# A change to a kernel

A Trainium2 kernel in Tile. Each change is traced through the code before it is run; then its result is given, and at the end why.

## The inputs

From the reference program:

~~~python
D_MODEL = 2048
BATCH = 1
SEQ = 512
DEPTH = 1
CHUNK = 64
D_MIX = D_MODEL
SSM_DIM = D_MIX // 4
SSM_GROUP_CH = 16
SSM_GROUPS = SSM_DIM // SSM_GROUP_CH
SSM_STATE = 64
CONV_DIM = D_MIX // 4
CONV_WIDTH = 3
ATTN_DIM = D_MIX - SSM_DIM - CONV_DIM
HEAD_DIM = 128
N_HEADS = ATTN_DIM // HEAD_DIM
IDX_HEADS = 16
IDX_DIM = 64
TOPK_MAX = 256
Q_BLOCK = CHUNK
D_FF = 4 * D_MODEL
ROPE_THETA = 10000.0
ALPHA = (2.0 * DEPTH) ** 0.25
BETA = (8.0 * DEPTH) ** -0.25
LN_EPS = 1e-5
RMS_EPS = 1e-6
DT_MIN = 1e-3
DT_MAX = 1e-1
IN_SPLITS = (SSM_DIM,
             CONV_DIM, CONV_DIM, CONV_DIM,
             ATTN_DIM, ATTN_DIM, ATTN_DIM,
             IDX_HEADS * IDX_DIM,
             IDX_DIM,
             IDX_HEADS)
D_IN = sum(IN_SPLITS)
kernel_name = "hybrid_s5_shortconv_dsa_deepnorm_adaln"
_first_inputs = setup_inputs
_narrow_inputs = setup_inputs
~~~

The reference program's inputs, by name, type and shape:

~~~text
x: float32 [1, 512, 2048]
c: float32 [1, 2048]
w_ada: float32 [1, 2048, 12288]
b_ada: float32 [1, 12288]
w_in: float32 [1, 2048, 6224]
lam_re: float32 [1, 32, 64]
lam_im: float32 [1, 32, 64]
log_dt: float32 [1, 32]
ssm_b_re: float32 [1, 32, 64, 16]
ssm_b_im: float32 [1, 32, 64, 16]
ssm_c_re: float32 [1, 32, 16, 64]
ssm_c_im: float32 [1, 32, 16, 64]
ssm_d: float32 [1, 512]
w_glu: float32 [1, 512, 512]
b_glu: float32 [1, 512]
conv_w: float32 [1, 3, 512]
gnorm_g: float32 [1, 2048]
w_o: float32 [1, 2048, 2048]
ln1_g: float32 [1, 2048]
ln1_b: float32 [1, 2048]
w_ff1: float32 [1, 2048, 8192]
w_ff2: float32 [1, 8192, 2048]
ln2_g: float32 [1, 2048]
ln2_b: float32 [1, 2048]
~~~

## The kernel

This version passes the check below. Parts that the changes do not touch are left out, as marked.

~~~python
import math
from contextlib import ExitStack
import numpy as np
import concourse.bass as bass
import concourse.tile as tile
from concourse import mybir
from concourse._compat import with_exitstack
F32 = mybir.dt.float32
F32R = mybir.dt.float32r
AF = mybir.ActivationFunctionType
OP = mybir.AluOpType
PSUM = bass.MemoryType.PSUM
SEQ, D, NT, KT = 512, 2048, 4, 16
ALPHA = 2.0 ** 0.25
LN_EPS, RMS_EPS = 1e-5, 1e-6
NH, HD = 8, 128
IH = 16
TOPK = 128
KGROUPS = ((0, 2), (2, 6), (6, 10), (10, 16))
PRIO = dict(cols=40000, ada_bias=4000, mod=4000, kw=4000, first=4000, evac=1000, values=300, att=600, mixer=150,
            wo=5000, ln1=150, ff1=3000, ff2=4000, tx=2000, ln2=150, index=-100, topk=60, rope=600, ssm0=600, ssm=300, glu=150,
            w_load0=4000, w_load1=300, w_load2=1500, w_load3=2500, w_split0=5000, w_split1=1000, w_split2=1500,
            w_split3=4000, ada_load0=4000, ada_load1=4000, ada_load2=1500, ada_load3=1000, ada0=5000, ada1=300,
            ada2=150, ada3=5000)
PUMP = dict(start=0, keys=2, values=0, conv=1, wo=1.5)
BIG = 1e30
TWO_PI = 2.0 * math.pi
PI_LO = float(np.nextafter(np.float32(math.pi), np.float32(0)))
C1 = 6.28125
C2 = TWO_PI - C1
MAGIC = 12582912.0
LN2_HI = 0.693359375
LN2_LO = math.log(2.0) - LN2_HI
COLS = {}
# ... lines 35 to 40 left out
NCOLS = _o
@with_exitstack
def trunk_kernel(ctx, tc, A, out):
    nc = tc.nc
    V, S, G, T = nc.vector, nc.scalar, nc.gpsimd, nc.tensor
    def act(o, i, f=AF.Copy, **kw):
        S.activation(o, i, f, **kw)
    def tt(o, a, b, op):
        V.tensor_tensor(o, a, b, op=op)
    def stt(o, a, s, b, op0, op1):
        V.scalar_tensor_tensor(o, a, s, b, op0=op0, op1=op1)
    def ts(o, a, s1, s2, op0, op1=None):
        if op1 is None:
            V.tensor_scalar(o, a, s1, None, op0=op0)
        else:
            V.tensor_scalar(o, a, s1, s2, op0=op0, op1=op1)
    P = ctx.enter_context(tc.tile_pool(name="keep", bufs=1))
    stage = ctx.enter_context(tc.tile_pool(name="stage", bufs=1))
    pools = {n: ctx.enter_context(tc.tile_pool(name="ps_" + n, bufs=b, space=PSUM))
             for n, b in (("mm", 4), ("sa", 2), ("sb", 1), ("sc", 1))}
    stage_no = [0]
    def prio(name):
        if name not in PRIO:
            name += str(stage_no[0])
        return tc.high_priority(offset=PRIO[name])
    def bank(n="mm"):
        return pools[n].tile([128, 512], F32, name=n)
    cols = P.tile([128, NCOLS], F32, name="cols")
    with prio("cols"):
        nc.sync.dma_start(cols, A["cols"])
    def col(n, i=0, w=1):
        o = COLS[n][0]
        return cols[:, o + i:o + i + w]
    ident = P.tile([128, 128], F32, name="ident")
# ... lines 75 to 77 left out
    ones = P.tile([128, 128], F32, name="ones")
    G.memset(ones, 1.0)
    eps = P.tile([128, 2], F32, name="eps")
# ... lines 81 to 83 left out
    acts = actp.enter_context(tc.tile_pool(name="actp", bufs=1, side="right")).tile(
        [128, KT, 2, SEQ], F32R, name="acts")
    adap = ExitStack()
    AZ = [adap.enter_context(tc.tile_pool(name="adap", bufs=1, reuse_waits="tile", side="right"))]
    def split(h, l, src):
        act(h, src)
        tt(l, src, h.bitcast(F32), OP.subtract)
    def load(src, shape, pool=None, tag="raw", bufs=4, prio_="w_load"):
        r = (pool or stage).tile(shape, F32, name=tag, bufs=bufs)
        with prio(prio_):
            nc.sync.dma_start(r, src)
        return r
    def w_split(src, kk, n, pool=None, tag="w"):
        h = (pool or stage).tile([128, kk, n], F32R, name=tag + "h", bufs=3)
        l = (pool or stage).tile([128, kk, n], F32R, name=tag + "l", bufs=3)
        with prio("w_split"):
            split(h, l, src)
        return h, l
    def w_ks(dram, k0, k1, tick, pool, w=2):
        for a in range(k0, k1, w):
            b = min(a + w, k1)
            if w == 1:
                tick(a)
            r = load(dram[a:b].rearrange("k p n -> p k n"), [128, b - a, 512], pool, "rw")
            if w > 1:
                tick(b - a)
            h, l = w_split(r, b - a, 512)
            for j in range(a, b):
                yield j, h[:, j - a], l[:, j - a]
    bg = []
    def tick(n=1):
        for _ in range(n):
            while bg:
                try:
                    next(bg[0])
                    break
                except StopIteration:
                    bg.pop(0)
    pump, owed = [0], [0.0]
    def pump_tick():
        owed[0] += pump[0]
        tick(int(owed[0]))
        owed[0] -= int(owed[0])
    def w_quads(dram, quads):
        for q in quads:
            r = load(dram[q], [128, 4, 512])
            pump_tick()
            for hf in range(2):
                h, l = w_split(r[:, 2 * hf:2 * hf + 2], 2, 512)
                for j in range(2):
                    yield 4 * q + 2 * hf + j, h[:, j], l[:, j]
    def w_keep(dram, quads, hs, ls):
        out = []
        for i, q in enumerate(quads):
            r = load(dram[q], [128, 4, 512])
            pump_tick()
            for c in range(0, 4, 2):
                o = 4 * i + c
                with prio("w_split"):
                    split(hs[:, o:o + 2], ls[:, o:o + 2], r[:, c:c + 2])
                out += [(4 * q + c + j, hs[:, o + j], ls[:, o + j]) for j in range(2)]
        return out
    def mm3(ps, wh, wl, xh, xl, start, stop):
        T.matmul(ps, wh, xh, start=start, stop=False)
        T.matmul(ps, wl, xh, start=False, stop=False)
        T.matmul(ps, wh, xl, start=False, stop=stop)
    def mm3s(ps, wh, wl, xh, xl, start, stop):
        T.matmul(ps, wh, xh, start=start, stop=False, skip_group_check=True)
        T.matmul(ps, wl, xh, start=False, stop=False, skip_group_check=True)
        T.matmul(ps, wh, xl, start=False, stop=stop, skip_group_check=True)
    def mm3n(ps, wh, wl, xh, xl, start, stop):
        T.matmul(ps, xh, wh, start=start, stop=False)
        T.matmul(ps, xh, wl, start=False, stop=False)
        T.matmul(ps, xl, wh, start=False, stop=stop)
    def ada_acc(srcs, n, brow=None, ways=1, pool=None):
        z = (pool or AZ[0]).tile([128, ways * n], F32, name="adaz", bufs=2 if pool else 1)
# ... lines 160 to 164 left out
        for s in srcs:
# ... lines 166 to 174 left out
            yield z
    def ada_block(blk, sink, row=False):
        src = [A["adaR"][blk][:, 2 * j:2 * j + 2] for j in range(8)]
        for z in ada_acc(src, 1024, A["bR"][blk:blk + 1, :] if row else None):
            yield
        sink(z)
    def to_rows(dst):
        def sink(z):
            for j in range(2):
                ps = bank("sc")
                T.matmul(ps, ones, z[:, j * 512:(j + 1) * 512], start=True, stop=True)
                act(dst(j), ps)
        return sink
    def to_cols(dst, bias):
        def sink(z):
            ps = bank("sc")
            for j in range(8):
                T.matmul(ps[:, j:j + 1], z[:, j * 128:(j + 1) * 128], ones[:, 0:1], start=True, stop=True)
            tt(dst, ps[:, 0:8], bias, OP.add)
        return sink
    mix = ExitStack()
    Y = mix.enter_context(tc.tile_pool(name="ypool", bufs=1))
    u_t = Y.tile([128, 4, SEQ], F32, name="u_t")
    mb = [None] + [Y.tile([128, (i + 1) * 128], F32, name=f"mb{i}") for i in range(1, 4)]
    idx = ExitStack()
    IX = idx.enter_context(tc.tile_pool(name="idx", bufs=1, reuse_waits="tile", side="right"))
    qi_n = [IX.tile([128, 1024], F32, name=f"qi_n{i}") for i in range(3)]
    kiwi = IX.tile([128, SEQ], F32, name="kiwi")
    dram = ctx.enter_context(tc.tile_pool(name="spill", bufs=1, space=bass.MemoryType.DRAM))
    q_d = dram.tile([NH, 128, SEQ], F32, name="q_d")
    k_d = dram.tile([NH, 128, SEQ], F32, name="k_d")
    v_d = dram.tile([NT, 128, 1024], F32, name="v_d")
    qst = ExitStack()
    QP = qst.enter_context(tc.tile_pool(name="qpool", bufs=1, reuse_waits="tile"))
    q_t = [QP.tile([128, 4, SEQ], F32, name=f"q_t{i}") for i in range(2)]
    first = ExitStack()
    FP = first.enter_context(tc.tile_pool(name="first", bufs=2, reuse_waits="tile"))
    ready = [0]
    def start_k(k, w):
# ... lines 214 to 223 left out
        ps = bank("sc")
        mod = FP.tile([128, 2 * w], F32, name="mod")
# ... lines 226 to 229 left out
        with prio("mod"):
# ... lines 231 to 233 left out
            for j in range(w):
                xk = FP.tile([128, SEQ], F32, name="xk")
                nc.sync.dma_start(xk, A["xT"][k + j])
                hf = FP.tile([128, SEQ], F32, name="hf")
# ... lines 238 to 241 left out
    def start_all():
        k = 0
        while k < KT:
            w = 1 if k < 2 else min(4, KT - k)
            yield from start_k(k, w)
            k += w
    bg.append(start_all())
    held = [bank("sa"), bank("sa"), bank("sb")]
    def ensure(k):
        while ready[0] <= k:
            tick()
    mod2 = P.tile([128, 4, KT], F32, name="mod2")
# ... lines 254 to 258 left out
    for gi, (k0, k1) in enumerate(KGROUPS):
        n_ada = 2 * (KGROUPS[gi + 1][1] - KGROUPS[gi + 1][0]) if gi + 1 < len(KGROUPS) else PUMP["start"]
        n_w = 5 * (k1 - k0) - (k1 - k0 if gi == 0 else 0)
        done = [0, 0]
        def pace(n):
            done[0] += n
            want = min(-(-done[0] * n_ada // n_w), n_ada)
            tick(want - done[1])
            done[1] = want
# ... lines 268 to 271 left out
        first_k, last_k = k0, k1 - 1
        def evac_acc(dst, ps):
            with prio("kw"):
                if gi == 0:
                    act(dst, ps)
                else:
                    tt(dst, ps, dst, OP.add)
# ... lines 279 to 283 left out
        for k, h, l in ws:
            rb = FP.tile([128, 1, 80], F32, name="rkw")
# ... lines 286 to 319 left out
    TB = tab.enter_context(tc.tile_pool(name="tables", bufs=1, reuse_waits="tile", side="right"))
    cos_t = TB.tile([128, SEQ], F32, name="cos_t")
    sin_t = TB.tile([128, SEQ], F32, name="sin_t")
    nc.sync.dma_start(cos_t, A["rope_q"][0])
    nc.sync.dma_start(sin_t, A["rope_q"][1])
    def rope_t(dst, src):
        sw = TB.tile([128, SEQ], F32, name="sw", bufs=2)
        act(sw[0:64], src[64:128])
        act(sw[64:128], src[0:64])
        tt(dst, src, cos_t, OP.mult)
        tt(sw, sw, sin_t, OP.mult)
        tt(dst, dst, sw, OP.add)
    ix2 = ExitStack()
    IX = ix2.enter_context(tc.tile_pool(name="idx2", bufs=1, reuse_waits="tile", side="right"))
    with prio("index"):
        cni = IX.tile([128, 3, 64], F32, name="cni")
        sni = IX.tile([128, 3, 64], F32, name="sni")
        nc.sync.dma_start(cni, A["rope_i"][0])
        nc.sync.dma_start(sni, A["rope_i"][1])
        ck = IX.tile([128, SEQ], F32, name="ck")
        nc.sync.dma_start(ck[0:64], A["rope_k"][0])
        nc.sync.dma_start(ck[64:128], A["rope_k"][1])
        ki_t = IX.tile([128, SEQ], F32, name="ki_t")
# ... lines 343 to 348 left out
        ks = IX.tile([128, 2, SEQ], F32R, name="ks")
        split(ks[0:64, 0], ks[0:64, 1], ki_t[0:64])
        act(ks[64:128], ks[0:64])
        wi_n = IX.tile([128, 3, 16], F32, name="wi_n")
        ps = bank("sa")
# ... lines 354 to 356 left out
        for t in range(3):
            nk = (t + 2) * 128
            qn = qi_n[t].rearrange("p (h d) -> p h d", h=IH)
            rot = IX.tile([128, IH, 64], F32, name="rot")
# ... lines 361 to 365 left out
            qs = IX.tile([128, 8, 2, 128], F32R, name="qs")
# ... lines 367 to 378 left out
            for h in range(IH):
# ... lines 380 to 382 left out
                r = IX.tile([128, SEQ], F32, name="relu", bufs=2)
# ... lines 384 to 388 left out
            with prio("topk"):
                V.memset(sc[0:64, nk - 64:nk], -2e38)
                for i in range(TOPK // 8):
                    m8 = IX.tile([128, 8], F32, name="m8", bufs=2)
# ... lines 393 to 401 left out
    def proj_t(dram, evac, quads=(0, 1, 2, 3), banks=None):
        banks = banks or [bank() for _ in range(4)]
        for i, (k, h, l) in enumerate(w_quads(dram, quads)):
            for m in range(4):
                mm3(banks[m], h[:, m * 128:(m + 1) * 128], l[:, m * 128:(m + 1) * 128],
                    acts[:, k, 0], acts[:, k, 1], i == 0, i == KT - 1)
        with prio("evac"):
            for m in range(4):
                evac(m, banks[m])
    def key_evac(m, ps):
        kt = TB.tile([128, SEQ], F32, name="kt", bufs=2)
        rope_t(kt, ps)
        nc.sync.dma_start(k_d[4 * b + m], kt)
# ... lines 415 to 420 left out
    def rms_rows(pool, acc, n_, b):
        ps = bank(b)
        for t in range(NT):
            T.matmul(ps[:, t:t + 1], acc[:, t * 128:(t + 1) * 128], ones[:, 0:1], start=True, stop=True)
        rs = pool.tile([128, NT], F32, name="st", bufs=4)
        act(rs, ps[:, 0:NT], AF.Sqrt, scale=1.0 / n_, bias=eps[:, 0:1])
        V.reciprocal(rs, rs)
        ps = bank(b)
        for t in range(NT):
            dg = pool.tile([128, 128], F32, name="dg", bufs=2)
            act(dg, ident, scale=rs[:, t:t + 1])
            T.matmul(ps[:, t * 128:(t + 1) * 128], ones, dg, start=True, stop=True)
        return ps
    def square_sum(pool, tiles, bufs=(2, 3)):
        acc = pool.tile([128, SEQ], F32, name="qh", bufs=bufs[0])
        act(acc, tiles[0], AF.Square)
        for y in tiles[1:]:
            sq = pool.tile([128, SEQ], F32, name="s", bufs=bufs[1])
            act(sq, y, AF.Square)
            tt(acc, acc, sq, OP.add)
        return acc
    ssm = ExitStack()
    SP = ssm.enter_context(tc.tile_pool(name="ssm", bufs=1, reuse_waits="tile", side="right"))
    def cmul(o, a, b, t):
        tt(t[0], a[0], b[0], OP.mult)
        tt(t[1], a[1], b[1], OP.mult)
        tt(o[0], t[0], t[1], OP.subtract)
        tt(t[0], a[0], b[1], OP.mult)
        tt(t[1], a[1], b[0], OP.mult)
        tt(o[1], t[0], t[1], OP.add)
    prm = SP.tile([128, 14, 16], F32, name="prm")
    def pv(i):
        return prm[:, i]
    nt = SP.tile([128, 16], mybir.dt.int32, name="nt")
    def exp_(o, x, t, n, m):
        ts(m, x, -87.3, None, OP.is_ge)
        ts(x, x, -87.3, 88.7, OP.max, OP.min)
        ts(n, x, 1.0 / math.log(2.0), MAGIC, OP.mult, OP.add)
        ts(n, n, MAGIC, None, OP.subtract)
        stt(x, n, -LN2_HI, x, OP.mult, OP.add)
        stt(x, n, -LN2_LO, x, OP.mult, OP.add)
        ts(t, x, 1.0 / 5040.0, None, OP.mult)
        for f in (720.0, 120.0, 24.0, 6.0, 2.0, 1.0):
            stt(t, t, 1.0 / f, x, OP.add, OP.mult)
        stt(t, t, 1.0, m, OP.add, OP.mult)
        ts(nt, n, 8388608.0, 127.0 * 8388608.0, OP.mult, OP.add)
        tt(o, t, nt.bitcast(F32), OP.mult)
    with prio("ssm0"):
# ... lines 469 to 475 left out
        ts(n, ang, 1.0 / TWO_PI, MAGIC, OP.mult, OP.add)
        ts(n, n, MAGIC, None, OP.subtract)
        stt(r, n, -C1, ang, OP.mult, OP.add)
        stt(r, n, -C2, r, OP.mult, OP.add)
        ts(r, r, PI_LO, -PI_LO, OP.min, OP.max)
        stt(t0, r, -1.0, r, OP.mult, OP.max)
        ts(t0, t0, -1.0, math.pi / 2, OP.mult, OP.add)
        act(sn, r, AF.Sin)
        act(cs, t0, AF.Sin)
        pw = SP.tile([128, 2, 16, 5], F32, name="pw")
# ... lines 486 to 492 left out
        V.reciprocal(den, den)
        ts(t0, pw[:, 0, :, 1], 1.0, None, OP.subtract)
        li1 = pw[:, 1, :, 1]
        tt(fr, t0, lr, OP.mult)
# ... lines 497 to 500 left out
        tt(t1, t0, li, OP.mult)
        tt(fi, fi, t1, OP.subtract)
        tt(fi, fi, den, OP.mult)
        def pwp(i, w=1):
            return pw[:, 0, :, i:i + w], pw[:, 1, :, i:i + w]
        tmp2 = SP.tile([128, 2, 16, 4], F32, name="tmp")
        def t2(w):
            return tmp2[:, 0, :, 0:w], tmp2[:, 1, :, 0:w]
# ... lines 509 to 511 left out
        pwr = SP.tile([128, 2, 16, 4], F32, name="pwr")
        for j in range(4):
            G.tensor_copy(pwr[:, :, :, j], pw[:, :, :, 3 - j])
        npw = SP.tile([128, 2, 16, 5], F32, name="npw")
        ts(npw, pw, -1.0, None, OP.mult)
        aj = SP.tile([128, 2, 16, 8], F32, name="aj")
        V.tensor_copy(aj[:, :, :, 0], pw[:, :, :, 4])
        def ajp(i, w=1):
            return aj[:, 0, :, i:i + w], aj[:, 1, :, i:i + w]
        def bcw(p, w):
            return tuple(x.to_broadcast([128, 16, w]) for x in p)
# ... lines 523 to 525 left out
        hs = SP.tile([128, 2, 16, 4], F32, name="hs")
# ... lines 527 to 530 left out
        ajs = SP.tile([128, 2, 16, 1], F32, name="ajs")
        hss = SP.tile([128, 2, 16, 4], F32, name="hss")
# ... lines 533 to 535 left out
        cl = SP.tile([128, 2, 4, 160], F32, name="cl")
        toep = SP.tile([128, 4, 128], F32, name="toep")
        G.memset(cl, 0.0)
        G.memset(toep, 0.0)
    def b5(x, s):
        return x.rearrange("p a (s g h) -> p a s g h", s=s, g=2)
    def outer(dst, a, b, s, op):
        for g in range(2):
            rows = slice(64 * g, 64 * g + 64)
            tt(b5(dst, s)[rows, :, :, g, :], a[rows], b[rows], op)
    def vb(x, s):
        return x[:, :, None, :].to_broadcast([128, 4, s, 16])
    def ssm_in(m):
        p4 = slice(4 * m, 4 * m + 4)
        def pb(x, s):
            return x[:, p4, 0:s, None].to_broadcast([128, 4, s, 16])
        bc = SP.tile([128, 4, 4, 16], F32, name="bc")
        nc.sync.dma_start(bc, A["ssm_bc"][:, :, p4])
        uc = SP.tile([128, 4, 128], F32, name="uc", bufs=2)
# ... lines 555 to 558 left out
        tmp = SP.tile([128, 2, 4, 5, 16], F32, name="tmp")
        bb = SP.tile([128, 2, 4, 16], F32, name="bb")
        f_b = tuple(f[:, p4, None].to_broadcast([128, 4, 16]) for f in (fr, fi))
        cmul((bb[:, 0], bb[:, 1]), f_b, (bc[:, 0], bc[:, 1]), (tmp[:, 0, :, 0], tmp[:, 1, :, 0]))
        bt = SP.tile([128, 2, 4, 128], F32, name="s4", bufs=2)
# ... lines 564 to 566 left out
        tt(tb_, pb(pwr[:, 1], 4), vb(bb[:, 1], 4), OP.mult)
        outer(bt[:, 0], ta, tb_, 4, OP.subtract)
        tt(ta, pb(pwr[:, 0], 4), vb(bb[:, 1], 4), OP.mult)
        tt(tb_, pb(pwr[:, 1], 4), vb(bb[:, 0], 4), OP.mult)
        outer(bt[:, 1], ta, tb_, 4, OP.add)
        bl = SP.tile([128, 2, 4, 128], F32, name="s4", bufs=2)
        for ri in range(2):
            ps = bank("sb")
            for p in range(4):
                T.transpose(ps[:, p * 128:(p + 1) * 128], bt[:, ri, p], ident)
            act(bl[:, ri].rearrange("p a b -> p (a b)"), ps)
        return p4, bc, bb, bl, uc
    def ssm_scan(p4, bc, bb, bl, uc):
        x = SP.tile([128, 2, 4, 128], F32, name="x")
        for ri in range(2):
            ps = bank("sb")
            for p in range(4):
                T.matmul(ps[:, p * 128:(p + 1) * 128], bl[:, ri, p], uc[:, p], start=True, stop=True)
            act(x[:, ri].rearrange("p a b -> p (a b)"), ps)
        xv = x.rearrange("p r a (s j) -> p r a s j", j=8)
        def step(dst, src, c, lv, n):
            w = SP.tile([128, 2, 2, 4, n], F32, name="w")
            tt(w[:, 0], src, c[0][:, 0:1, p4, lv:lv + 1].to_broadcast([128, 2, 4, n]), OP.mult)
            tt(w[:, 1], src[:, ::-1], c[1][:, :, p4, lv:lv + 1].to_broadcast([128, 2, 4, n]), OP.mult)
            tt(dst, dst, w[:, 0], OP.add)
            tt(dst, dst, w[:, 1], OP.add)
        for j in range(1, 8):
            step(xv[:, :, :, :, j], xv[:, :, :, :, j - 1], (aj, ajs), 0, 16)
# ... lines 595 to 597 left out
        for ri in range(2):
            dst = xv[:, ri, :, 1:16, 0:7]
            for cc in range(2):
                w = SP.tile([128, 4, 15, 7], F32, name="w")
                e = xv[:, (ri + cc) % 2, :, 0:15, 7:8].to_broadcast([128, 4, 15, 7])
                tt(w, e, aj[:, cc, p4, None, 0:7].to_broadcast([128, 4, 15, 7]), OP.mult)
                tt(dst, dst, w, OP.subtract if (ri, cc) == (0, 1) else OP.add)
        return x
    def ssm_direct(p4, bc, bb):
        def pb(x, s):
            return x[:, p4, 0:s, None].to_broadcast([128, 4, s, 16])
        tmp = SP.tile([128, 2, 4, 5, 16], F32, name="tmp")
        ta, tb_ = tmp[:, 0], tmp[:, 1]
        tt(ta, pb(pw[:, 0], 5), vb(bc[:, 2], 5), OP.mult)
        tt(tb_, pb(pw[:, 1], 5), vb(bc[:, 3], 5), OP.mult)
        outer(cl[:, 0], ta, tb_, 5, OP.subtract)
        tt(ta, pb(npw[:, 1], 5), vb(bc[:, 2], 5), OP.mult)
        tt(tb_, pb(npw[:, 0], 5), vb(bc[:, 3], 5), OP.mult)
        outer(cl[:, 1], ta, tb_, 5, OP.add)
        br = SP.tile([128, 2, 4, 128], F32, name="s4", bufs=2)
        G.memset(br, 0.0)
        for ri in range(2):
            for g in range(2):
                rows = slice(64 * g, 64 * g + 64)
                act(b5(br[:, ri], 4)[rows, :, :, g, :],
                    bb[rows, ri, :, None, :].to_broadcast([64, 4, 4, 16]))
        ps = bank("sb")
        for p in range(4):
            o = ps[:, p * 128:(p + 1) * 128]
            T.matmul(o, br[:, 0, p], cl[:, 0, p, 0:128], start=True, stop=False)
            T.matmul(o, br[:, 1, p], cl[:, 1, p, 0:128], start=False, stop=True)
        psv = ps.rearrange("p (a b) -> p a b", a=4)
        for s in range(4):
            rows = slice(32 * s, 32 * s + 32)
            act(toep[rows, :, 32 * s:128], psv[rows, :, 0:128 - 32 * s])
    def ssm_out(m, uc, x):
        ps = bank("sb")
        for p in range(4):
            o = ps[:, p * 128:(p + 1) * 128]
            T.matmul(o, toep[:, p], uc[:, p], start=True, stop=False)
            T.matmul(o[:, 1:128], cl[:, 0, p, 32:160], x[:, 0, p, 0:127], start=False, stop=False)
            T.matmul(o[:, 1:128], cl[:, 1, p, 32:160], x[:, 1, p, 0:127], start=False, stop=True)
        yt = SP.tile([128, SEQ], F32, name="uc", bufs=2)
        yv = yt.rearrange("p (c s) -> p s c", s=4)
        for t in range(4):
            for p in range(4):
                act(yv[32 * p:32 * p + 32, t], ps[32 * t:32 * t + 32, p * 128:(p + 1) * 128])
        stt(u_t[:, m], u_t[:, m], col("d", m), yt, OP.mult, OP.add)
        act(u_t[:, m], u_t[:, m], AF.Gelu_apprx_tanh)
    with prio("ssm"):
# ... lines 648 to 657 left out
    GL = glu.enter_context(tc.tile_pool(name="glu", bufs=1, reuse_waits="tile", side="right"))
    with prio("glu"):
        wg = GL.tile([128, 4, 512], F32, name="wg")
        nc.sync.dma_start(wg, A["wglu"])
        sig = GL.tile([128, 4, SEQ], F32, name="sig")
        for m in range(4):
            ps = bank("sb")
            for k in range(4):
                T.matmul(ps, wg[:, k, m * 128:(m + 1) * 128], u_t[:, k], start=(k == 0), stop=(k == 3))
# ... lines 667 to 669 left out
        ps = rms_rows(GL, square_sum(GL, [u_t[:, m] for m in range(4)], (1, 1)), 512, "sb")
        for m in range(4):
            stt(u_t[:, m], u_t[:, m], col("gn", m), ps, OP.mult, OP.mult)
    vp = ExitStack()
    VP = vp.enter_context(tc.tile_pool(name="vpool", bufs=3, reuse_waits="tile"))
    pump[0] = PUMP["values"]
    for b in range(2):
        banks = [bank() for _ in range(NT)]
        for k, h, l in w_quads(A["wv"][b], range(4)):
            for t in range(NT):
                tk = slice(t * 128, (t + 1) * 128)
                mm3n(banks[t], h, l, acts[:, k, 0, tk], acts[:, k, 1, tk], k == 0, k == KT - 1)
        for t in range(NT):
          with prio("values"):
            ve = VP.tile([128, 512], F32, name="ve")
# ... lines 685 to 687 left out
    AT = mix.enter_context(tc.tile_pool(name="att", bufs=1, reuse_waits="tile"))
    y_d = dram.tile([NH, 128, SEQ], F32, name="y_d")
    mb0 = AT.tile([128, 128], F32, name="mb0")
    G.memset(mb0, 0.0)
    G.memset(mb0[0:64, 64:128], -BIG)
    mb[0] = mb0
    scale = HD ** -0.5
    sqa = AT.tile([128, SEQ], F32, name="sqa")
    with prio("att"):
        for h in range(NH):
            qh = AT.tile([128, SEQ], F32, name="qh", bufs=2)
            kh = AT.tile([128, SEQ], F32, name="kh")
            vh = AT.tile([128, NT, 128], F32, name="vh")
# ... lines 701 to 703 left out
            pt = [AT.tile([128, SEQ - 128 * j], F32, name=f"pt{j}") for j in range(NT)]
            for t in range(NT):
                nk = (t + 1) * 128
                ps = bank("sa")
                T.matmul(ps[:, 0:nk], qh[:, t * 128:(t + 1) * 128], kh[:, 0:nk], start=True, stop=True)
                s = AT.tile([128, SEQ], F32, name="s", bufs=3)
                st = AT.tile([128, 4], F32, name="st", bufs=4)
                V.tensor_tensor_reduce(s[:, 0:nk], ps[:, 0:nk], mb[t], -scale, 3e38, OP.add, OP.min, st[:, 0:1])
                act(s[:, 0:nk], s[:, 0:nk], AF.Exp, scale=-1.0, bias=st[:, 0:1], accum_out=st[:, 1:2])
                V.reciprocal(st[:, 2:3], st[:, 1:2])
                act(s[:, 0:nk], s[:, 0:nk], scale=st[:, 2:3])
                pb_ = bank("sa")
                for j in range(t + 1):
                    T.transpose(pb_[:, j * 128:(j + 1) * 128], s[:, j * 128:(j + 1) * 128], ident)
                for j in range(t + 1):
                    act(pt[j][:, (t - j) * 128:(t - j + 1) * 128], pb_[:, j * 128:(j + 1) * 128])
            po = bank("sa")
            for j in range(NT):
                T.matmul(po[:, j * 128:], vh[:, j], pt[j], start=(j == 0), stop=(j == NT - 1))
# ... lines 723 to 726 left out
            else:
                sq = AT.tile([128, SEQ], F32, name="s", bufs=3)
                act(sq, qh, AF.Square)
                tt(sqa, sqa, sq, OP.add)
    rsa = AT.tile([128, SEQ], F32, name="rsa")
    act(rsa, rms_rows(AT, sqa, 1024, "sa"))
    pump[0] = PUMP["conv"]
    CV = mix.enter_context(tc.tile_pool(name="conv", bufs=1, reuse_waits="tile"))
    z_t = CV.tile([128, 4, SEQ], F32, name="z_t")
    proj_t(A["wconv"][0], lambda m, ps: act(z_t[:, m], ps))
    def conv_h(m, ps):
        tt(z_t[:, m], ps, z_t[:, m], OP.mult)
    def conv_b(m, ps):
        y = CV.tile([128, SEQ], F32, name="cy")
        act(y, z_t[:, m], scale=col("cw", 3 * m + 2))
        stt(y[:, 1:], z_t[:, m, 0:SEQ - 1], col("cw", 3 * m + 1), y[:, 1:], OP.mult, OP.add)
        stt(y[:, 2:], z_t[:, m, 0:SEQ - 2], col("cw", 3 * m), y[:, 2:], OP.mult, OP.add)
        tt(z_t[:, m], ps, y, OP.mult)
    proj_t(A["wconv"][1], conv_h)
    korder = (0, 2, 3, 1)
    proj_t(A["wconv"][2], conv_b, korder)
    with prio("mixer"):
        for k in range(4):
            split(acts[:, k, 0], acts[:, k, 1], u_t[:, k])
        for h in range(NH):
            yh = AT.tile([128, SEQ], F32, name="s", bufs=3)
            nc.sync.dma_start(yh, y_d[h])
            stt(yh, yh, col("gn", 8 + h), rsa, OP.mult, OP.mult)
            split(acts[:, 8 + h, 0], acts[:, 8 + h, 1], yh)
        ps = rms_rows(AT, square_sum(AT, [z_t[:, m] for m in range(4)]), 512, "sa")
        for m in range(4):
            stt(z_t[:, m], z_t[:, m], col("gn", 4 + m), ps, OP.mult, OP.mult)
            split(acts[:, 4 + m, 0], acts[:, 4 + m, 1], z_t[:, m])
    glu.close()
    mix.close()
    stats = P.tile([128, NT, 4, 6], F32, name="stats")
    mv = P.tile([128, NT, 4], F32, name="mv")
    res = ExitStack()
    R = res.enter_context(tc.tile_pool(name="resid", bufs=1, reuse_waits="tile"))
    r1 = R.tile([128, NT, D], F32, name="r1")
    wo = ExitStack()
    WO = wo.enter_context(tc.tile_pool(name="wo", bufs=2, reuse_waits="tile"))
    def g1_tile(j):
        g1s.append(WO.tile([128, 512], F32, name="g1", bufs=3))
        return g1s[-1]
    pump[0] = PUMP["wo"]
    stage_no[0] = 2
    g1_jobs = [ada_block(j, to_rows(g1_tile), True) for j in range(2)]
    bg.extend([g1_jobs[0], mod_jobs[3], g1_jobs[1]])
    xwh = WO.tile([128, 8, 512], F32R, name="xwh", bufs=1)
    xwl = WO.tile([128, 8, 512], F32R, name="xwl", bufs=1)
    for nb in range(4):
        banks = [bank() for _ in range(NT)]
        last = nb == 3
        def part(t, i, k, h, l):
            tk = slice(t * 128, (t + 1) * 128)
            mm3n(banks[t], h, l, acts[:, k, 0, tk], acts[:, k, 1, tk], i == 0, i == KT - 1)
        for i, w in enumerate(w_quads(A["wo"][nb], korder[:2] if last else korder)):
            for t in range(NT):
                part(t, i, *w)
# ... lines 787 to 793 left out
        for t in range(NT):
          with prio("wo"):
            o = r1[:, t, nb * 512:(nb + 1) * 512]
            xr = WO.tile([128, 512], F32, name="xr", bufs=2)
            nc.sync.dma_start(xr, A["x"][t * 128:(t + 1) * 128, nb * 512:(nb + 1) * 512])
            tt(o, banks[t], g1s[nb], OP.mult)
            stt(o, xr, ALPHA, o, OP.mult, OP.add)
            V.bn_stats(out=stats[:, t, nb], in_=o)
    ts(mod2[:, 0], mod2[:, 0], 1.0, None, OP.add)
# ... lines 803 to 805 left out
    def ln_scalars(t):
        V.bn_aggr(out=mv[:, t, 0:2], in_=stats[:, t].rearrange("p a b -> p (a b)"))
        act(mv[:, t, 2:3], mv[:, t, 1:2], AF.Sqrt, bias=eps[:, 1:2])
        V.reciprocal(mv[:, t, 2:3], mv[:, t, 2:3])
        stt(mv[:, t, 3:4], mv[:, t, 0:1], -1.0, mv[:, t, 2:3], OP.mult, OP.mult)
    stage_no[0] = 3
    hx_d = dram.tile([128, KT, SEQ], F32, name="hx_d")
    xn_d = dram.tile([NT, 128, D], F32, name="xn_d")
    h_d = dram.tile([16, 128, 4, SEQ], F32, name="h_d")
    ff1_w = w_quads(A["wff1"][0], range(4))
    ff1_first = [next(ff1_w) for _ in range(6)]
    with prio("ln1"):
        for t in range(NT):
            ln_scalars(t)
            act(r1[:, t], r1[:, t], AF.Identity, scale=mv[:, t, 2:3], bias=mv[:, t, 3:4])
            tk = slice(t * 128, (t + 1) * 128)
            for kq in range(4):
                ps = bank(("sa", "sb")[kq % 2])
                for j in range(4):
                    k = 4 * kq + j
                    T.transpose(ps[:, j * 128:(j + 1) * 128], r1[:, t, k * 128:(k + 1) * 128], ident)
                hf = WO.tile([128, 4, 128], F32, name="hf2", bufs=3)
                for j in range(4):
                    k = 4 * kq + j
                    o = ps[:, j * 128:(j + 1) * 128]
                    if j % 2 == 0:
                        act(hf[:, j], o, AF.Identity, scale=mod2[:, 0, k:k + 1], bias=mod2[:, 1, k:k + 1])
                    else:
                        ts(hf[:, j], o, mod2[:, 0, k:k + 1], mod2[:, 1, k:k + 1], OP.mult, OP.add)
                split(acts[:, 4 * kq:4 * kq + 4, 0, tk], acts[:, 4 * kq:4 * kq + 4, 1, tk], hf)
                nc.sync.dma_start(hx_d[:, 4 * kq:4 * kq + 4, tk], hf)
            nc.sync.dma_start(xn_d[t], r1[:, t])
    wo.close()
    adap.close()
    res.close()
    TX = ctx.enter_context(tc.tile_pool(name="tx", bufs=1, reuse_waits="tile"))
    def tx_tile():
        return TX.tile([128, 8, 2, 256], F32R, name="tx", bufs=3)
    units = [0]
    def banks4():
        units[0] += 1
        return [bank(n) for n in (("mm",) * 4 if units[0] % 2 == 0 else ("sa", "sa", "sb", "mm"))]
    banks = [bank() for _ in range(4)]
    for hf in range(2):
        tk = slice(256 * hf, 256 * hf + 256)
        for i, (k, h, l) in enumerate(ff1_first):
            for m in range(4):
                mm3(banks[m][:, tk], h[:, m * 128:(m + 1) * 128], l[:, m * 128:(m + 1) * 128],
                    acts[:, k, 0, tk], acts[:, k, 1, tk], hf == 0 and i == 0, False)
    for k, h, l in ff1_w:
        for m in range(4):
            mm3(banks[m], h[:, m * 128:(m + 1) * 128], l[:, m * 128:(m + 1) * 128],
                acts[:, k, 0], acts[:, k, 1], False, k == KT - 1)
    ph1 = ExitStack()
    ST = ph1.enter_context(tc.tile_pool(name="str", bufs=1, reuse_waits="tile"))
    def st_tile():
        return ST.tile([128, 4, 256], F32, name="st", bufs=4)
    def ev_tile():
        return ST.tile([128, 512], F32, name="ev", bufs=6)
    with prio("ff1"):
        for m in range(4):
            r = ev_tile()
            act(r, banks[m], AF.Relu)
            act(r, r, AF.Square)
            nc.sync.dma_start(h_d[0][:, m], r)
    t3, n2, n1 = tx_tile(), tx_tile(), tx_tile()
    lo_t, hi_t = slice(0, 256), slice(256, 512)
    def quarter(i, j):
        v = acts[:, 8 * i:8 * i + 8, :, (lo_t, hi_t)[j]]
        return v
    b11, t4, b21, b22 = quarter(0, 0), quarter(0, 1), quarter(1, 0), quarter(1, 1)
    with prio("tx"):
        for c in range(2):
            kk = slice(4 * c, 4 * c + 4)
            def get(i, j):
                o = st_tile()
                nc.sync.dma_start(o, hx_d[:, 8 * i + 4 * c:8 * i + 4 * c + 4, (lo_t, hi_t)[j]])
                return o
            def parts(dst, o):
                split(dst[:, kk, 0], dst[:, kk, 1], o)
            a, b_ = get(0, 0), get(0, 1)
            tt(a, a, b_, OP.subtract)
            d = get(1, 1)
            parts(n1, a)
            tt(b_, d, b_, OP.subtract)
            parts(t3, b_)
            stt(a, a, -1.0, d, OP.mult, OP.subtract)
            parts(n2, a)
            d = get(1, 0)
            stt(a, a, -1.0, d, OP.mult, OP.subtract)
            parts(t4, a)
    def ff1_unit(b):
        lo, hi, s1, s2 = [None] * 2, [None] * 2, [None] * 2, [None] * 2
        for c in range(2):
            lo[c] = load(A["wff1"][b][c], [128, 4, 512])
            if c == 0:
                hi[c] = load(A["wff1"][b][2], [128, 4, 512])
            else:
                hi[c] = load(A["wff1"][b][3], [128, 4, 512], ST, "rawx", 1)
        ca, cb = slice(0, 256), slice(256, 512)
        def form(name, c):
            a11, a21, a12, a22 = lo[c][:, :, ca], lo[c][:, :, cb], hi[c][:, :, ca], hi[c][:, :, cb]
            if name == "a11":
                return a11
            if name == "s3":
                s1[c], s2[c] = st_tile(), st_tile()
                tt(s1[c], a21, a22, OP.add)
                tt(s2[c], s1[c], a11, OP.add)
                tt(a11, a11, a21, OP.add)
                return a11
            if name == "s2":
                return s2[c]
            if name == "a12":
                return a12
            if name == "s1":
                return s1[c]
            if name == "a22":
                return a22
            tt(s2[c], s2[c], a12, OP.add)
            return s2[c]
        def product(ps, name, x, start, stop):
            for c in range(2):
                h = stage.tile([128, 4, 256], F32R, name="wh", bufs=3)
                l = stage.tile([128, 4, 256], F32R, name="wl", bufs=3)
                with prio("w_split"):
                    split(h, l, form(name, c))
                for k in range(4):
                    for m in range(2):
                        w = slice(m * 128, m * 128 + 128)
                        mm3s(ps[:, m * 256:m * 256 + 256], h[:, k, w], l[:, k, w], x[:, 4 * c + k, 0],
                            x[:, 4 * c + k, 1], start and (c, k, m) == (0, 0, 0), stop and (c, k, m) == (1, 3, 1))
        def copy(ps):
            o = ev_tile()
            with prio("ff1"):
                act(o, ps)
            return o
        def done(o, ps, m0, j, neg):
            with prio("ff1"):
                if o is None:
                    o = ev_tile()
                    act(o, ps, AF.Relu)
                else:
                    tt(o, ps, o, OP.add)
                    act(o, o, AF.Relu, scale=-1.0 if neg else 1.0)
                act(o, o, AF.Square)
                nc.sync.dma_start(h_d[b][:, m0:m0 + 2, (lo_t, hi_t)[j]], o.rearrange("p (m n) -> p m n", m=2))
        x, z, v = bank(), bank(), bank("sa")
        product(x, "a11", b11, True, False)
        e1 = copy(x)
        product(z, "s3", t3, True, False)
        e3 = copy(z)
        product(x, "s2", n2, False, False)
        e2 = copy(x)
        product(v, "a12", b21, True, True)
        done(e1, v, 0, 0, False)
        product(x, "s1", n1, False, False)
        done(e3, x, 2, 1, True)
        product(z, "a22", t4, False, True)
        done(e2, z, 2, 0, True)
        product(x, "s4", b22, False, True)
        done(None, x, 0, 1, False)
    for b in range(1, 16):
        ff1_unit(b)
    ph1.close()
    actp.close()
    NE, EB = 8, 3
    FF = ctx.enter_context(tc.tile_pool(name="ff", bufs=1, reuse_waits="tile", side="right"))
    ffa = FF.tile([128, NT, D], F32, name="ffa")
    g2 = FF.tile([128, D], F32, name="g2")
    AZ[0] = FF
    bg.extend(ada_block(6 + j, to_rows(lambda i, j=j: g2[:, (2 * j + i) * 512:(2 * j + i + 1) * 512]), True)
              for j in range(2))
    pump[0] = 1
    def hidden(e):
        out = []
        for i in range(2):
            r = load(h_d[2 * e + i], [128, 4, 512])
            o = TX.tile([128, 4, 2, SEQ], F32R, name="tx", bufs=3)
            with prio("w_split"):
                for c in range(0, 4, 2):
                    split(o[:, c:c + 2, 0], o[:, c:c + 2, 1], r[:, c:c + 2])
            out.append(o)
        return out
    def ff2_done(e, nb, t, ps):
        cs_ = slice(nb * 512, (nb + 1) * 512)
        with prio("ff2"):
            o = ffa[:, t, cs_]
# ... lines 993 to 996 left out
            else:
                y = FF.tile([128, 512], F32, name="y", bufs=2)
# ... lines 999 to 1002 left out
    def ff2_part(h1, ps, t, w):
        k, h, l = w
        tk = slice(t * 128, (t + 1) * 128)
        x = h1[k // 4][:, k % 4]
        mm3n(ps, h, l, x[:, 0, tk], x[:, 1, tk], k == 0, k == 7)
    def ff2(e, nb, h1):
        banks = banks4()
        for w in w_quads(A["wff2"][e][nb], range(2)):
            for t in range(NT):
                ff2_part(h1, banks[t], t, w)
        for t in range(NT):
            ff2_done(e, nb, t, banks[t])
    for e in range(NE):
        h1 = hidden(e)
        if e == EB:
            while bg:
                tick()
            for nb in range(4):
                cs_ = slice(nb * 512, (nb + 1) * 512)
                g_ = FF.tile([128, 512], F32, name="lng")
                b_ = FF.tile([128, 512], F32, name="lnb")
                nc.sync.dma_start(g_, A["ln1g"][0:1, cs_].to_broadcast([128, 512]))
                nc.sync.dma_start(b_, A["ln1b"][0:1, cs_].to_broadcast([128, 512]))
                ts(g_, g_, ALPHA, None, OP.mult)
                ts(b_, b_, ALPHA, None, OP.mult)
                for t in range(NT):
                    y = FF.tile([128, 512], F32, name="y", bufs=2)
                    nc.sync.dma_start(y, xn_d[t][:, cs_])
                    tt(y, y, g_, OP.mult)
                    tt(y, y, b_, OP.add)
                    o = ffa[:, t, cs_]
                    tt(o, o, g2[:, cs_], OP.mult)
# ... lines 1035 to 1041 left out
    free = [FF.tile([128, 8, 512], F32R, name="wkeep", bufs=3) for _ in range(3)]
    free.append(TX.tile([128, 8, 512], F32R, name="tx", bufs=3))
    ws = [w_keep(A["wff2"][e][2 + i], (0, 1), free[2 * i], free[2 * i + 1]) for i in range(2)]
    gb = []
    for n in ("ln2g", "ln2b"):
        gb.append(stage.tile([128, D], F32, name="raw", bufs=4))
        nc.sync.dma_start(gb[-1], A[n].to_broadcast([128, D]))
    for t in range(NT):
        for i in range(2):
            ps = bank()
            for w in ws[i]:
                ff2_part(h1, ps, t, w)
# ... lines 1054 to 1056 left out
        for q in range(4):
            cs_ = slice(512 * q, 512 * q + 512)
            o = ffa[:, t, cs_]
            if t == NT - 1 and q == 0:
                stt(o, o, mv[:, t, 0:1], gb[0][:, cs_], OP.subtract, OP.mult)
                stt(o, o, mv[:, t, 2:3], gb[1][:, cs_], OP.mult, OP.add)
            else:
                act(o, o, AF.Identity, scale=mv[:, t, 2:3], bias=mv[:, t, 3:4])
                tt(o, o, gb[0][:, cs_], OP.mult)
                tt(o, o, gb[1][:, cs_], OP.add)
            nc.sync.dma_start(out[t * 128:(t + 1) * 128, cs_], o)
def _rope(seq, dim):
    inv = np.float32(1.0) / (np.float32(10000.0) ** (np.arange(0, dim, 2, dtype=np.float32) / np.float32(dim)))
    ang = np.arange(seq, dtype=np.float32)[:, None] * inv[None, :]
    c, s = np.cos(ang).astype(np.float32), np.sin(ang).astype(np.float32)
    return np.concatenate([c, c], 1), np.concatenate([-s, s], 1)
def _layout(i):
    i = {k: np.asarray(v) for k, v in i.items()}
    c_ = np.ascontiguousarray
    def blocks(w, kk, n=512):
        K, N = w.shape
        return c_(w.reshape(K // (128 * kk), kk, 128, N // n, n).transpose(3, 0, 2, 1, 4))
    def cols(v):
        return v.reshape(-1, 128).T
    def states(v):
        v = v.reshape((16, 2, 64) + v.shape[2:])
        return np.moveaxis(v, 0, 2).reshape((128, 16) + v.shape[3:])
    a = {}
    x = i["x"][0]
    a["x"] = c_(x)
    a["xT"] = c_(x.T.reshape(KT, 128, SEQ))
    wa = i["w_ada"][0].reshape(16, 128, 6, D)
    ba = i["b_ada"][0].reshape(6, D)
    sc = wa[:, :, 1].reshape(16, 128, KT, 128)
    sh = wa[:, :, 0].reshape(16, 128, KT, 128)
    ss = np.concatenate([sc, sh], 3).reshape(16, 128, KT * 256).transpose(1, 0, 2)
    a["adaS2"] = c_(np.stack([ss[:, :, :512], ss[:, :, 3584:]]))
    a["adaS4"] = c_(ss[:, :, 512:3584].reshape(128, 16, 3, 1024).transpose(2, 0, 1, 3))
    b_s = np.stack([ba[1].reshape(KT, 128), ba[0].reshape(KT, 128)], 1)
    rest = [2, 3, 4, 5]
    a["adaR"] = c_(np.concatenate([wa[:, :, p].reshape(16, 128, 2, 1024).transpose(2, 1, 0, 3) for p in rest], 0))
    a["bR"] = c_(np.concatenate([ba[p].reshape(2, 1024) for p in rest], 0))
    w = i["w_in"][0]
    a["wA"] = blocks(w[:, 0:512], 1)[0, :, :, 0]
    a["wkw"] = blocks(w[:, 6144:6224], 1, 80)[0, :, :, 0]
    a["wqi"] = blocks(w[:, 5120:6144], 1)[:, :, :, 0]
    a["wq"] = blocks(w[:, 2048:3072], 1)[:, :, :, 0]
    a["wk"] = blocks(w[:, 3072:4096], 4)
    a["wv"] = blocks(w[:, 4096:5120], 4)
    a["wconv"] = blocks(np.concatenate([w[:, 1536:2048], w[:, 512:1024], w[:, 1024:1536]], 1), 4)
    a["wo"] = blocks(i["w_o"][0], 4)
    a["wff1"] = blocks(i["w_ff1"][0], 4)
    a["wff2"] = c_(i["w_ff2"][0].reshape(8, 2, 4, 128, 4, 512).transpose(0, 4, 1, 3, 2, 5))
    a["wglu"] = blocks(i["w_glu"][0], 4)[0, 0]
    cw = i["conv_w"][0].reshape(3, 4, 128).transpose(2, 1, 0).reshape(128, 12)
    parts = dict(c=cols(i["c"][0]), lr=states(i["lam_re"][0]), li=states(i["lam_im"][0]),
                 ldt=states(np.repeat(i["log_dt"][0][:, None], 64, 1)), d=cols(i["ssm_d"][0]),
                 bglu=cols(i["b_glu"][0]), gn=cols(i["gnorm_g"][0]), cw=cw, ln1g=cols(i["ln1_g"][0]),
                 ln1b=cols(i["ln1_b"][0]), bS=cols(b_s), b2=cols(ba[3:5]))
    a["cols"] = c_(np.concatenate([parts[n] for n in COLS], 1))
    a["ssm_bc"] = c_(np.stack([states(i["ssm_b_re"][0]), states(i["ssm_b_im"][0]),
                               states(i["ssm_c_re"][0].transpose(0, 2, 1)),
                               states(i["ssm_c_im"][0].transpose(0, 2, 1))], 1))
    for n in ("ln1", "ln2"):
        a[n + "g"], a[n + "b"] = c_(i[n + "_g"]), c_(i[n + "_b"])
    cq, sq = _rope(SEQ, HD)
    a["rope_q"] = c_(np.stack([cq.T, sq.T]))
    ci, si = _rope(SEQ, 64)
    a["rope_k"] = c_(np.stack([ci.T, si.T]))
    a["rope_i"] = c_(np.stack([t[128:].reshape(3, 128, 64).transpose(1, 0, 2) for t in (ci, si)]))
    return a
def kernel(**inputs):
    import concourse.bacc as _bacc
    from concourse.bass_utils import run_bass_kernel_spmd as _run
    nc = _bacc.Bacc("TRN2", target_bir_lowering=False, num_devices=1)
    arrays, args = {}, {}
    for name, a in _layout(inputs).items():
        arrays[f"in_{name}_dram"] = a
        args[name] = nc.dram_tensor(f"in_{name}_dram", a.shape, mybir.dt.from_np(a.dtype), kind="ExternalInput").ap()
    out = nc.dram_tensor("out_0_dram", (SEQ, D), F32, kind="ExternalOutput").ap()
    with tile.TileContext(nc) as tc:
        trunk_kernel(tc, args, out)
    r = _run(nc, [arrays], core_ids=[0])
    return r.results[0]["out_0_dram"].reshape(1, SEQ, D)
~~~

## The check

Each version is built for the chip and then run in the instruction-level simulator with its race detector on. The run must end, and the outputs must be finite and agree with the reference within bounds. A version can fail by a data race, a semaphore race, a deadlock, NaN or inf, wrong values, a read of memory that it has not written, or a refusal by the build. The simulator fills memory that was never written with NaN and refuses most reads of bytes that still belong to an earlier tile. Tile gives a tile its slot at its first write; tiles of one tag take their slots in the order in which the code first writes them, while other ready work may be reordered; a deadlock over slots is found when the kernel is built.

## Change 1, to the kernel above

~~~diff
--- before.py
+++ after.py
@@ -895,40 +895,35 @@
             stt(a, a, -1.0, d, OP.mult, OP.subtract)
             parts(t4, a)
     def ff1_unit(b):
-        lo, hi, s1, s2 = [None] * 2, [None] * 2, [None] * 2, [None] * 2
-        for c in range(2):
-            lo[c] = load(A["wff1"][b][c], [128, 4, 512])
-            if c == 0:
-                hi[c] = load(A["wff1"][b][2], [128, 4, 512])
-            else:
-                hi[c] = load(A["wff1"][b][3], [128, 4, 512], ST, "rawx", 1)
-        ca, cb = slice(0, 256), slice(256, 512)
-        def form(name, c):
-            a11, a21, a12, a22 = lo[c][:, :, ca], lo[c][:, :, cb], hi[c][:, :, ca], hi[c][:, :, cb]
+        q = A["wff1s"][b - 1]
+        def quarter_of(i, tag="raw"):
+            return load(q[i], [128, 8, 256], *((stage, "raw", 4) if tag == "raw" else (ST, tag, 3)))
+        def plus(o, i):
+            with prio("w_load"):
+                nc.gpsimd.dma_start(o, q[i], accum_op=OP.add)
+            return o
+        src = {}
+        def form(name):
             if name == "a11":
-                return a11
+                src[name] = quarter_of(0)
+                src["s"] = plus(quarter_of(2, "sum"), 3)
+                return src[name]
+            if name == "s1":
+                return src["s"]
+            if name == "s2":
+                return plus(src["s"], 0)
+            if name == "s4":
+                return plus(src["s"], 1)
             if name == "s3":
-                s1[c], s2[c] = st_tile(), st_tile()
-                tt(s1[c], a21, a22, OP.add)
-                tt(s2[c], s1[c], a11, OP.add)
-                tt(a11, a11, a21, OP.add)
-                return a11
-            if name == "s2":
-                return s2[c]
-            if name == "a12":
-                return a12
-            if name == "s1":
-                return s1[c]
-            if name == "a22":
-                return a22
-            tt(s2[c], s2[c], a12, OP.add)
-            return s2[c]
+                return plus(quarter_of(2, "sum"), 0)
+            return quarter_of({"a12": 1, "a22": 3}[name])
         def product(ps, name, x, start, stop):
+            f = form(name)
             for c in range(2):
                 h = stage.tile([128, 4, 256], F32R, name="wh", bufs=3)
                 l = stage.tile([128, 4, 256], F32R, name="wl", bufs=3)
                 with prio("w_split"):
-                    split(h, l, form(name, c))
+                    split(h, l, f[:, 4 * c:4 * c + 4])
                 for k in range(4):
                     for m in range(2):
                         w = slice(m * 128, m * 128 + 128)
@@ -942,28 +937,28 @@
         def done(o, ps, m0, j, neg):
             with prio("ff1"):
                 if o is None:
-                    o = ev_tile()
-                    act(o, ps, AF.Relu)
+                    o, i = ev_tile(), ps
                 else:
                     tt(o, ps, o, OP.add)
-                    act(o, o, AF.Relu, scale=-1.0 if neg else 1.0)
+                    i = o
+                act(o, i, AF.Relu, scale=-1.0 if neg else 1.0)
                 act(o, o, AF.Square)
                 nc.sync.dma_start(h_d[b][:, m0:m0 + 2, (lo_t, hi_t)[j]], o.rearrange("p (m n) -> p m n", m=2))
-        x, z, v = bank(), bank(), bank("sa")
+        x, w, v = bank(), bank(), bank("sa")
         product(x, "a11", b11, True, False)
         e1 = copy(x)
-        product(z, "s3", t3, True, False)
-        e3 = copy(z)
+        product(w, "s1", n1, True, False)
+        e3 = copy(w)
+        product(v, "a12", b21, True, True)
+        done(e1, v, 0, 0, False)
         product(x, "s2", n2, False, False)
         e2 = copy(x)
-        product(v, "a12", b21, True, True)
-        done(e1, v, 0, 0, False)
-        product(x, "s1", n1, False, False)
+        product(w, "s4", b22, False, True)
+        done(e2, w, 0, 1, False)
+        product(x, "s3", t3, False, False)
         done(e3, x, 2, 1, True)
-        product(z, "a22", t4, False, True)
-        done(e2, z, 2, 0, True)
-        product(x, "s4", b22, False, True)
-        done(None, x, 0, 1, False)
+        product(x, "a22", t4, False, True)
+        done(None, x, 2, 0, True)
     for b in range(1, 16):
         ff1_unit(b)
     ph1.close()
@@ -1105,7 +1100,9 @@
     a["wv"] = blocks(w[:, 4096:5120], 4)
     a["wconv"] = blocks(np.concatenate([w[:, 1536:2048], w[:, 512:1024], w[:, 1024:1536]], 1), 4)
     a["wo"] = blocks(i["w_o"][0], 4)
-    a["wff1"] = blocks(i["w_ff1"][0], 4)
+    w1 = i["w_ff1"][0]
+    a["wff1"] = blocks(w1[:, :512], 4)
+    a["wff1s"] = c_(w1[:, 512:].reshape(2, 8, 128, 15, 2, 256).transpose(3, 4, 0, 2, 1, 5).reshape(15, 4, 128, 8, 256))
     a["wff2"] = c_(i["w_ff2"][0].reshape(8, 2, 4, 128, 4, 512).transpose(0, 4, 1, 3, 2, 5))
     a["wglu"] = blocks(i["w_glu"][0], 4)[0, 0]
     cw = i["conv_w"][0].reshape(3, 4, 128).transpose(2, 1, 0).reshape(128, 12)
~~~

### Trace

1. The diff, hunk by hunk.
- `ff1_unit`: the loads of `lo`, `hi` and tag "rawx" (pool ST, 1 buffer) go. `quarter_of` loads a [128, 8, 256] quarter into `stage` tag "raw" or into ST tag "sum" with 3 buffers. `plus` adds a DRAM quarter with an accumulating DMA on `nc.gpsimd`.
- `form`: the VectorE sums become these DMAs, and `src` carries the running sum.
- `product`: `form(name)` is called once, and `f[:, 4*c:4*c+4]` is split.
- `done`: the None case now takes `scale=-1.0 if neg`.
- The product sequence is reordered, and bank `z` becomes `w`.
- `_layout`: "wff1" keeps the first 512 columns, and "wff1s" holds the other 15 blocks as quarters.

2. Layout. `w1[:, 512:]` is 2048 x 7680. It is reshaped to (2, 8, 128, 15, 2, 256) and transposed by (3,4,0,2,1,5), giving (block, column half, K half, p, k, n). Merging axes 1 and 2 gives index 2*column half + K half.
- q[0] is K low, columns low: old a11.
- q[1] is K high, columns low: old a12 (`hi[..ca]`).
- q[2] is K low, columns high: old a21 (`lo[..cb]`).
- q[3] is old a22.

`A["wff1s"][b - 1]` for b=1 starts at column 512, b=8 at 4096, and b=15 at 7680, ending at 8192. The remaining reader, `A["wff1"][0]`, gets shape (4, 128, 4, 512), which `w_quads` expects. The indices close.

3. Are the sums right? "a11" makes s = q2 + q3 = a21+a22. "s1" returns it. "s2" adds q0, giving a21+a22+a11. "s4" adds q1, giving all four. "s3" is a fresh tile, q2 + q0 = a21+a11. These are the old s1, s2, s4 and s3. The calls come in the order a11, s1, a12, s2, s4, s3, a22, so each in-place addition is written after the splits that read the previous value.

4. Does the algebra survive the reorder? From the "tx" block: n1 = B11-B12, t3 = B22-B12, n2 = B12-B11-B22, t4 = B11-B12+B22-B21. Call the products P1=a11·b11, P2=a12·b21, P3=s4·b22, P4=a22·t4, P5=s1·n1, P6=s2·n2, P7=s3·t3.
- Old outputs: P1+P2 at (0,0), P1+P6+P5+P3 at (0,1), -(P7+P1+P6+P5) at (2,1), and -(P1+P6+P7+P4) at (2,0).
- New: e1=P1, e3=P5, `done(e1, v, 0, 0)` = P1+P2. Then x=P1+P6=e2, w=P5+P3, and `done(e2, w, 0, 1)` gives P1+P6+P5+P3. Next x=P1+P6+P7, and `done(e3, x, 2, 1, True)` adds P5 and negates. Finally x gains P4, and `done(None, x, 2, 0, True)` negates through the activation scale.

All four agree. In the None case `i = ps`, so `act(o, ps, Relu, scale=-1)` writes o before it is squared.

5. PSUM flags. Bank x starts at a11 (c,k,m)=(0,0,0). That first matmul clears the bank's bits, so the m=1 columns overwrite first and accumulate later. The s2, s3 and a22 products use start False. Bank w starts at s1 and continues at s4; v has start and stop together. Each group has its own bank. Does `w = slice(...)` destroy the bank name? That assignment is local to `product`, where the bank is `ps`. No clash.

6. Is the accumulating DMA legal? The Trainium skill's DMA page ties per-element accumulation to the GpSimd path, and `nc.gpsimd.dma_start(..., accum_op=OP.add)` is on it. Both sides are F32, so there is no cast. Each partition has a contiguous run of 8*256 = 2048 elements, equal to the 2048-element limit stated for the inline adder. The destination is SBUF and names each element once. The same page demands a wait on an earlier writer of those bytes. The load and the accumulation both write the same tile `o`, and Tile derives the write-after-write dependency and its semaphore. Likewise the splits read that tile and are ordered on either side.

7. Slots. One unit first writes sum tile A (s1, s2, s4) and then B (s3), against 3 slots. A's last reader is the s4 split, which depends on nothing in B. Unit 2's A takes slot 2 and its B takes slot 0, by then last read by unit 1's s4. "raw" gets a11, a12, a22: three tiles per unit in four slots, each read only by its own split. The "ev" tag takes e1, e3, e2 and the last output: four of six. No cycle appears.

8. Space in the first feed-forward phase, per partition. Open pools are keep, stage, acts (right side), TX and ST; `wo`, `adap` and `res` are closed before TX. In bytes:
- stage: raw 4 x 8192 = 32768, wh 3 x 4096 = 12288, wl 12288; total 57344.
- acts: 16*2*512*4 = 65536.
- TX: 3 x 8*2*256*4 = 49152.
- ST before: st 4 x 4096 = 16384, ev 6 x 2048 = 12288, rawx 8192; total 36864.
- ST after: 16384 + 12288 + sum 3 x 8192 = 24576; total 53248.
- keep, printed tiles: cols 196*4 = 784 from the widths in `parts`, ident 512, ones 512, eps at least 8, mod2 256, stats 384, mv 64; about 2520.

Before: 57344+65536+49152+36864+2520 = 211416. After: 227800. `st_tile` is still used by `get`, so its 16384 bytes stay, although `form` no longer takes any.

9. Which limit applies? The SBUF page gives 224 KiB active less 16 KiB of DMA descriptor scratch, about 208 KiB = 212992 bytes. The old total fits with 1576 bytes left; the new one exceeds it by 14808. Could the whole 229376 bytes be available, where 227800 would fit? Other phases test this. In ln1: r1 32768, WO (g1 6144, xwh and xwl 32768, xr 4096, hf2 6144) 49152, acts 65536, adaz 4096, stage 57344, keep 2520; total 211416 again. In the last phase: ffa 32768, g2 8192, y 4096, lng and lnb 4096, wkeep 49152, adaz 4096, TX 49152, stage 57344, keep 2520; also 211416. Three phases that peak just under 212992 point to that ceiling. The change also newly uses the software descriptor path, the one the scratch exists for. Left-out lines could only add to the sum, save for a setting of the scratch size in a part not printed.

10. Weighing. Algebra, layout, PSUM flags, slot order and the accumulating DMA's legality hold on the printed lines. The space does not: ST grows by 16384 bytes where 1576 were free, on every schedule and before any instruction runs. The forecast is a refusal by the build for lack of SBUF when the "str" pool is placed. The remaining doubt is whether the scratch is really withheld.

Verdict before the run: the build refuses it (chance of passing: 17 in 100).

### Result

The version was refused by the build.

~~~text
ValueError: Not enough space for pool "str" with 52 kb per partition, max_allocated=0 in MemoryType.SB. There was 37.34375 kb per partition left
  Pool allocated at kernel.py:860
  line 1135, in kernel: trunk_kernel(tc, args, out)
~~~

## Trying a fix

Steps 8 to 10 found this: the 52 kb asked for "str" are the 53248 bytes of "st", "ev" and "sum", against 37.34375 kb left. The repair must free 14.65625 kb; "st", now used only by `get` before the units, can share the three "sum" slots.

~~~diff
--- before.py
+++ after.py
@@ -860,5 +860,5 @@
     ST = ph1.enter_context(tc.tile_pool(name="str", bufs=1, reuse_waits="tile"))
     def st_tile():
-        return ST.tile([128, 4, 256], F32, name="st", bufs=4)
+        return ST.tile([128, 4, 256], F32, name="sum", bufs=3)
     def ev_tile():
         return ST.tile([128, 512], F32, name="ev", bufs=6)
~~~

The pool falls to 12288 + 24576 = 36864 bytes, 36 kb, and fits. The new risk is three slots for four `get` tiles per pass: `a`, `b_` and the first `d` fill them, but `b_` and that `d` finish before the second `d` is needed, so no cycle forms. What remains is a hidden fault in the accumulating DMAs or in the values, which the refused version never ran. Chance of passing: 85 in 100.

The patched version passed the check.

The run confirms that the pool fits at 36 kb and that the product order, layout and accumulating DMAs pass too; it was not run on a chip. The patch cures the fault for the check. It gives up one buffer of the "tx" block and makes the first "sum" tiles wait for `get` tiles. Cutting "sum" to one buffer instead would also total 36864 bytes.

## Why change 1 failed

The rule is the message's own: a pool must fit in what the open pools leave. The Trainium skill's page "SBUF — State Buffer" gives about 208 KiB usable per partition, which agrees with the amount left. Before the change "rawx" took 8192 bytes where "sum" takes 24576, so the pool was 36864 bytes and fitted with 1376 to spare.

On a chip. The build refuses this version, so no program exists and nothing reaches a chip.

The trace in hindsight. The forecast was right. Steps 8 and 9 decided it, by adding up the open pools and setting the total with the 53248-byte pool against a 212992-byte ceiling. Step 9 is slightly off: "fits with 1576 bytes left" should be 1376, since 38240 - 36864 = 1376, and "exceeds it by 14808" should be 15008. Step 10 repeats "where 1576 were free"; 1376 were. The 2520 bytes for the keep pool, summed without padding, and the ceiling of about 208 KiB are together 200 bytes off the amount left. The result settles step 9's doubt whether 227800 bytes could fit: they could not. The patched version keeps the accumulating DMAs, layout and product order, so steps 2 to 6 are supported by its pass.

To carry over. When a change adds a buffered tag to a pool, total that pool with every tag that still has a caller elsewhere, and set it against what the pools open at that point leave, in bytes; a helper no longer used by the changed function may still hold its slots for another block.
